# A change to a kernel

A Trainium2 kernel in raw Bass. Each change is traced through the code before it is run; then its result is given, and at the end why.

## The inputs

From the reference program:

~~~python
D_MODEL = 1024
BATCH = 1
SEQ = 256
DEPTH = 2
GRID_W = 64
CTX_LEN = 256
EPS = 1e-6
N_MOD = 6
SSD_HEADS = 16
SSD_HEAD_DIM = 64
SSD_INNER = SSD_HEADS * SSD_HEAD_DIM
SSD_GROUPS = 4
SSD_STATE = 128
SSD_CONV = 5
SSD_CHUNK = 128
SSD_BC = SSD_GROUPS * SSD_STATE
SSD_CONV_DIM = SSD_INNER + 2 * SSD_BC
SSD_STATE_COLS = SSD_CONV_DIM + 2 * SSD_HEADS
CF_CH = 1024
CF_KERNEL = 31
AB_IN = SSD_INNER + SSD_STATE_COLS + 2 * CF_CH
AB_OUT = SSD_INNER + CF_CH
HG_HEADS = 8
HG_DK = 128
HG_DV = D_MODEL // HG_HEADS
HG_KEY = HG_HEADS * HG_DK
HG_VAL = HG_HEADS * HG_DV
HG_CHUNK = 64
HG_IN = HG_KEY + 2 * HG_VAL + 2 * HG_KEY
N_EXPERTS = 16
N_EXPERT_GROUPS = 4
EXPERTS_PER_GROUP = N_EXPERTS // N_EXPERT_GROUPS
TOP_K = 2
D_EXPERT = 512
N_EVEN = (DEPTH + 1) // 2
N_ODD = DEPTH // 2
ROPE_THETA = 10000.0
NORM_EPS = 1e-6
NEG_INF = -1e30
TINY = 1e-30
D_FF = 2816
Q_BLOCK = 128
MLA_HEADS = 8
MLA_NOPE = 64
MLA_ROPE = 32
MLA_V = 64
MLA_Q_LORA = 256
MLA_KV_LORA = 128
GLA_HEADS = 4
def setup_inputs(seed=0):
    out = dict(first_inputs(seed))
    for name, value in second_inputs(seed + 1).items():
        if name != "x":
            out[name + "_2"] = value
    return out
def setup_inputs(seed=0):
    import zlib
    import numpy as np
    out = dict(_drawn_inputs(seed))
    spreads = {}
    factors = {'hg_lb': 4.181,
     'ffn_norm_2': 3.403,
     'mix_norm_2': 3.073,
     'mla_q_norm_2': 8.0,
     'mla_kv_norm_2': 8.0,
     'gla_b_a_2': 3.239,
     'gla_out_norm_2': 7.05,
     'nsa_pos_k_2': 8.0,
     'final_norm_2': 8.039,
     'nsa_pos_v_2': 8.0}
    for name, (base, spread) in spreads.items():
        noise = np.random.default_rng([zlib.crc32(name.encode()), seed]).standard_normal(out[name].shape)
        drawn = base * np.exp(spread * noise) if base else spread * noise
        out[name] = jnp.asarray(drawn.astype(out[name].dtype))
    for name, factor in factors.items():
        out[name] = (out[name] * factor).astype(out[name].dtype)
    return out
~~~

## The kernel

This version passes the check below. Parts that the changes do not touch are left out, as marked.

~~~python
from contextlib import ExitStack, contextmanager
import numpy as np
import concourse.bass as bass
from concourse import mybir
F32 = mybir.dt.float32
F32R = mybir.dt.float32r
U32 = mybir.dt.uint32
ALU = mybir.AluOpType
ACT = mybir.ActivationFunctionType
AX = mybir.AxisListType
P = 128
D = 1024
KD = D // P
SEQ = 256
TT = 2 * SEQ
NT = TT // P
# ... lines 17 to 45 left out
TWO_PI_PARTS = [6.28125]
# ... lines 47 to 58 left out
    def load(self, sp, area, after, sem=None):
# ... lines 60 to 69 left out
def stage(nc, names):
    handles = {name: nc.alloc_semaphore(name=f"{name}_{nc.next_id()}") for name in names.split()}
    with nc.Block() as block:
        yield block, handles
    nc.clear_and_free_semaphores(list(handles.values()))
    nc.all_engine_barrier()
# ... lines 76 to 83 left out
class Program:
    def __init__(self, nc, ctx, d, out):
        self.nc, self.ctx, self.d, self.out = nc, ctx, d, out
        sb = self.sb
        self.ring = Ring(nc, ctx)
        self.open_residual()
        self.H = sb(ctx, "normed", [P, KD, TT])
# ... lines 91 to 94 left out
        self.ps = ctx.enter_context(nc.psum_tensor("ps", [P, 8, 512], F32))
        self.eps = sb(ctx, "eps", [P, 1])
# ... lines 97 to 100 left out
    def sb(self, ctx, name, shape, dt=F32, side=None):
        return ctx.enter_context(self.nc.sbuf_tensor(f"{name}_{self.nc.next_id()}", shape, dt, side=side))
    def open_residual(self):
        self.residual = ExitStack()
        self.X = self.sb(self.residual, "residual", [P, KD, TT], F32, "right")
        self.R = self.X[:].rearrange("p k t -> p (k t)")[:, 0:2 * D].rearrange("p (t d) -> p t d", t=2)
    def v(self, name, i=0, n=1, p=P):
        c = VCOL[name] + i
        return self.vec[0:p, c:c + n]
    def c(self, name, n=P, p=P, off=0):
        c = CCOL[name] + off
        return self.cst[0:p, c:c + n]
# ... lines 113 to 152 left out
    def first_norm(self, xh, xl, scratch):
        nc, ring, ps, mod, d, cond, H, X = self.nc, self.ring, self.ps, self.mod, self.d, self.cond, self.H, self.X
        parts, rows, rstd = scratch[:, 0, 0:TT], scratch[:, 2:4, 0:512], scratch[:, 4, 0:8]
        diag = scratch[:, 1, 0:TT].rearrange("p (t n) -> p t n", t=NT)
        cols = [(c, slice(c * SEQ, (c + 1) * SEQ)) for c in range(2)]
        with stage(nc, "vec_in cst_in x_in eps_set cleared silu_done used rows_copied turned added scales act_squared dve_squared "
                       "summed copied totals rooted inverted diag_made spread over_rms act_h dve_h hi_done lo_done") as (block, s):
            @block.sync
            def _(sp):
                sp.dma_start(X[:].rearrange("p k t -> p (k t)"), d["x"]).then_inc(s["x_in"], 16)
                for area in "AB":
                    ring.load(sp, area, None)
                for i in range(3):
                    ring.load(sp, "AB"[i % 2], i + 1, s["used"])
                ring.load(sp, "C", None)
                ring.load(sp, "D", None)
                ring.load(sp, "B", 4, s["used"])
            @block.scalar
            def _(act):
# ... lines 172 to 176 left out
                def result(k):
                    act.wait_ge(s["over_rms"], k + 1)
                    act.wait_ge(s["scales"], k // 4 + 1)
                    for c, t in cols:
                        nc.scalar.activation(H[:, k, t], H[:, k, t], ACT.Identity, bias=self.m(0, 0, k, c),
                                             scale=self.scale_mod[:, 0, k, c:c + 1]).then_inc(s["act_h"], 1)
# ... lines 183 to 215 left out
            def _(dve):
# ... lines 217 to 232 left out
                def bias(q):
# ... lines 234 to 243 left out
                one = rstd.rearrange("p (t n) -> p t n", n=2)[:, :, 0:1]
                V.tensor_tensor(diag, self.c("ident").unsqueeze(1).to_broadcast([P, NT, P]), one.to_broadcast([P, NT, P]),
                                ALU.mult).then_inc(s["diag_made"], 1)
# ... lines 247 to 288 left out
                    last = nc.tensor.matmul(ps[32 * (k % 4):32 * (k % 4) + 32, 4, :], self.c("ones", 32), H[:, k, :],
                                            start=(k < 4), stop=(k >= 4))
# ... lines 291 to 294 left out
                    last = nc.tensor.matmul(ps[:, 5, 2 * t:2 * t + 2], parts[:, t * P:(t + 1) * P], self.c("ones", 2), start=True, stop=True)
# ... lines 296 to 300 left out
                    last = nc.tensor.matmul(ps[:, 6, t * P:(t + 1) * P], self.c("ones"), diag[:, t, :], start=True, stop=True)
# ... lines 302 to 318 left out
    def credit(self, engine, sem, column=1):
# ... lines 320 to 325 left out
    def rms_norm(self, src, dst, chunks, tokens, scale, shift=None, permuted=False, eps=None):
        nc, ps = self.nc, self.ps
# ... lines 328 to 330 left out
        with ExitStack() as ctx:
            sq = self.sb(ctx, "squares", [P, groups, tokens])
            parts = self.sb(ctx, "square_parts", [P, tokens])
            rstd = self.sb(ctx, "rstd", [P, 2 * nt])
            diag = self.sb(ctx, "rstd_diagonal", [P, nt, P])
            with stage(nc, "act_squared dve_squared summed copied totals rooted inverted diag_made spread scaled shifted") as (block, s):
                @block.scalar
                def _(act):
# ... lines 339 to 345 left out
                    nc.scalar.activation(rstd[:], ps[:, 1, 0:2 * nt], ACT.Sqrt, bias=self.eps[:, 0:1],
                                         scale=1.0 / (32 * chunks * P)).then_inc(s["rooted"], 1)
                    if shift is not None:
                        for k in range(chunks):
                            act.wait_ge(s["scaled"], (k + 1) * len(halves))
                            for c, t in halves:
                                nc.scalar.activation(dst(k, t), dst(k, t), ACT.Identity,
                                                     bias=shift(k, c)).then_inc(s["shifted"], 1)
# ... lines 354 to 358 left out
                        nc.tensor.matmul(ps[32 * j:32 * j + 32, 0, 0:tokens], self.c("ones", 32), sq[:, j, :],
                                         start=(k < groups), stop=(k >= chunks - groups)).then_inc(s["summed"], 1)
                    pe.wait_ge(s["copied"], 1)
                    for t in range(nt):
                        last = nc.tensor.matmul(ps[:, 1, 2 * t:2 * t + 2], parts[0:rows, t * P:(t + 1) * P], self.c("ones", 2, p=rows),
                                                start=True, stop=True)
# ... lines 365 to 367 left out
                        last = nc.tensor.matmul(ps[:, 2, t * P:(t + 1) * P], self.c("ones"), diag[:, t, :], start=True, stop=True)
                    last.then_inc(s["spread"], 1)
                @block.vector
                def _(dve):
# ... lines 372 to 379 left out
                    one = rstd[:].rearrange("p (t n) -> p t n", n=2)[:, :, 0:1]
                    nc.vector.tensor_tensor(diag[:], self.c("ident").unsqueeze(1).to_broadcast([P, nt, P]),
                                            one.to_broadcast([P, nt, P]), ALU.mult).then_inc(s["diag_made"], 1)
# ... lines 383 to 407 left out
    def out_projection(self, panels, kchunks, rhs, layer, tokens, permuted=False, scale=None):
        nc, ring, ps, X = self.nc, self.ring, self.ps, self.X
        per = 4096 // kchunks // P
        SLOTS, AHEAD, PK = 4, 3, 8
        parts = kchunks // PK
# ... lines 413 to 421 left out
        with ExitStack() as ctx:
# ... lines 423 to 426 left out
            with stage(nc, "x_hi x_lo hi_done lo_done pieces_used added") as (block, s):
# ... lines 428 to 443 left out
                def _(sp):
                    for i, area in enumerate(panels):
                        ring.load(sp, area, per * parts * (i + 1), s["lo_done"])
# ... lines 447 to 468 left out
                def _(dve):
# ... lines 470 to 475 left out
                    for k in range(kchunks):
                        dve.wait_ge(s["x_hi"], k + 1)
                        nc.vector.tensor_tensor(xl[:, k, :], rhs(k), xh[:, k, :].bitcast(F32), ALU.subtract).then_inc(s["x_lo"], 1)
# ... lines 479 to 499 left out
    def even_in(self, Z, XBC, U, dt_tok, LA):
        nc, ring, ps, H = self.nc, self.ring, self.ps, self.H
# ... lines 502 to 505 left out
        with ExitStack() as ctx:
# ... lines 507 to 547 left out
            with stage(nc, "hi_done lo_done pieces_used wdt_in rows_in act_read x_copied u_zeroed x_zeroed dt_sum dt_read gated "
# ... lines 549 to 603 left out
                def _(sp):
                    sp.dma_start(wdt[:].rearrange("p k n -> p (k n)"), self.d["w_dt"]).then_inc(s["wdt_in"], 16)
                    sp.dma_start(drow[:], self.d["ssd_rows"].partition_broadcast(P)).then_inc(s["rows_in"], 16)
                    for i, area in enumerate(areas):
                        for h in range(4):
                            ring.load(sp, "CD"[h % 2], 4 * i + h + 1, s["m_used"])
                        ring.load(sp, area, 8 * (i + 1), s["lo_done"])
                @block.scalar
                def _(act):
# ... lines 613 to 624 left out
                    def state_silu(c):
                        act.wait_ge(s["tap"], STATE_TAPS[c // 2][0] - 1 + c % 2)
                        nc.scalar.activation(XBC[:, c, :, 2:2 + SEQ], acc[:, c % 2, :].rearrange("p (s t) -> p s t", s=2),
                                             ACT.Silu).then_inc(s["xbc_out"], 1)
# ... lines 629 to 631 left out
                    for p in range(NPIECE):
# ... lines 633 to 637 left out
                        if p == 4:
                            act.wait_ge(s["rows_in"], 16)
                            nc.scalar.activation(aneg[:], drow[:, 32:64], ACT.Exp).then_inc(s["act_prep"], 1)
                            act.wait_ge(s["prep"], 1)
                            nc.scalar.activation(raw_dt, raw_dt, ACT.Exp).then_inc(s["act_prep"], 1)
                            act.wait_ge(s["act_prep"], 2)
                            nc.scalar.activation(raw_dt, raw_dt, ACT.Ln, bias=1.0).then_inc(s["act_prep"], 1)
# ... lines 645 to 656 left out
                        if half and n >= STATE:
                            act.wait_ge(ring.chunk_done, base + n + 1)
                            nc.scalar.activation(Z[:, n - STATE, :], ps[:, n % NB, :], ACT.Silu).then_inc(s["act_read"], 1)
# ... lines 660 to 667 left out
                def _(pool):
                    nc.gpsimd.memset(U[:], 0.0).then_inc(s["u_zeroed"], 1)
                    nc.gpsimd.memset(XBC[:], 0.0).then_inc(s["x_zeroed"], 1)
# ... lines 671 to 705 left out
                def _(dve):
                    link = chain(dve, s["small"])
                    taps = all_taps(dve)
                    def lo(p):
                        dve.wait_ge(s["hi_done"], p + 1)
                        nc.vector.tensor_tensor(wl[:, p % SLOTS, :].rearrange("p (k n) -> p k n", k=4), raw(p),
                                                wh[:, p % SLOTS, :].bitcast(F32).rearrange("p (k n) -> p k n", k=4),
                                                ALU.subtract).then_inc(s["lo_done"], 1)
# ... lines 714 to 716 left out
                    for p in range(NPIECE):
# ... lines 718 to 720 left out
                        if p == 3:
                            dve.wait_ge(s["dt_sum"], 1)
                            nc.vector.tensor_copy(dt_tok[:].rearrange("p t n -> p (t n)"), ps[:, TB, 0:128]).then_inc(s["dt_read"], 1)
                            dve.wait_ge(s["dt_read"], 1)
                            dve.wait_ge(s["rows_in"], 16)
                            link(nc.vector.tensor_tensor(raw_dt, dt_tok[:], drow[:, 0:32].unsqueeze(1).to_broadcast([P, NT, 32]), ALU.add))
# ... lines 727 to 729 left out
                        if p == 6:
                            dve.wait_ge(s["act_prep"], 3)
                            dve.wait_ge(s["prep"], 1)
                            nc.vector.tensor_tensor(dt_tok[:], mag, raw_dt, ALU.add).then_inc(s["prep"], 1)
                            dve.wait_ge(s["prep"], 2)
                            link(nc.vector.scalar_tensor_tensor(
                                out=LA[:], in0=dt_tok[:], scalar=-1.0, in1=aneg[:].unsqueeze(1).to_broadcast([P, NT, 32]),
# ... lines 737 to 752 left out
                        for m in range(dve_taps(p), dve_taps(p + 1)):
                            next(taps)
                    for _ in taps:
                        pass
                    self.add_bias(dve, FIRST + 19, ps[:, TB, 0:8], s["m_turned"], 20, s["m_added"])
                    dve.wait_ge(s["m_added"], 20)
                    for n in (1, 2, 3):
# ... lines 760 to 814 stand in the diff
        orders = [[2, 3, 0, 1], [3, 2, 1, 0]]
        steps = [(d, t) for d in range(2) for t in orders[d]]
        with ExitStack() as ctx:
            tok = self.sb(ctx, "xb_tokens", [P, NT, 12, P])
            acum = self.sb(ctx, "acum", [P, NT, 32])
# ... lines 820 to 866 stand in the diff
            Gm = self.sb(ctx, "cb_masked", [P, 512])
            E = self.sb(ctx, "decay", [P, 3, 512])
            EA = self.sb(ctx, "exp_acum", [P, 2, 512])
            with stage(nc, "cb_done gm_done xdt_done xw_done bcast_done diff_done relu_done exp_done ea_done "
                           "m_done cp_done y_sum y_added s_sum s_scaled s_done gated") as (block, s):
                units = [(i, g) for i in range(len(steps)) for g in range(4)]
# ... lines 873 to 875 left out
                def _(pe):
                    def cb(i):
# ... lines 878 to 880 left out
                        for g in range(4):
                            last = nc.tensor.matmul(ps[:, 6, g * P:(g + 1) * P], xbc(8 + g, t), xbc(12 + g, t), start=True, stop=True)
                        last.then_inc(s["cb_done"], 1)
                    def bcast(u):
# ... lines 885 to 887 left out
                        if u >= 2:
                            pe.wait_ge(s["diff_done"], u - 1)
                            pe.wait_ge(s["ea_done"], u - 1)
                        for h in range(4):
                            col = 16 * d + 4 * g + h
                            last = nc.tensor.matmul(ps[:, b, h * P:(h + 1) * P], LA[:, t, col:col + 1].to_broadcast([P, P]),
                                                    self.c(("upper", "lower")[d]), start=True, stop=True)
                        last.then_inc(s["bcast_done"], 1)
                    def outputs(u):
# ... lines 897 to 922 left out
                        nc.tensor.matmul(ps[:, sb_, 0:256], tok[:, t, 8 + g, :], xw[:, g * 256:(g + 1) * 256],
# ... lines 924 to 934 left out
                def _(dve):
                    def masked(i):
# ... lines 937 to 940 left out
                        nc.vector.tensor_tensor(Gm[:].rearrange("p (g t) -> p g t", g=4), ps[:, 6, :].rearrange("p (g t) -> p g t", g=4),
                                                self.c(("upper", "lower")[d]).unsqueeze(1).to_broadcast([P, 4, P]),
# ... lines 943 to 966 left out
                    def diff(u):
# ... lines 968 to 973 left out
                        nc.vector.tensor_tensor(E[:, u % 3, :].rearrange("p (h t) -> p h t", h=4), a,
                                                ps[:, banks(u)[0], :].rearrange("p (h t) -> p h t", h=4),
                                                ALU.subtract).then_inc(s["diff_done"], 1)
                    def weight(u):
                        i, g = units[u]
                        dve.wait_ge(s["exp_done"], u + 1)
# ... lines 980 to 984 left out
                    def add_y(u):
# ... lines 986 to 988 left out
                        y = Y[:, 2 * g:2 * g + 2, t * P:(t + 1) * P]
# ... lines 990 to 1010 left out
                def _(act):
                    for u in range(len(units)):
                        b = banks(u)[0]
                        act.wait_ge(s["diff_done"], u + 1)
                        nc.scalar.activation(E[:, u % 3, :], E[:, u % 3, :], ACT.Relu).then_inc(s["relu_done"], 1)
                        act.wait_ge(s["relu_done"], u + 1)
                        nc.scalar.activation(E[:, u % 3, :], E[:, u % 3, :], ACT.Exp, scale=-1.0).then_inc(s["exp_done"], 1)
# ... lines 1018 to 1020 left out
                        nc.scalar.activation(EA[:, u % 2, :], ps[:, b, :], ACT.Exp).then_inc(s["ea_done"], 1)
                @block.gpsimd
                def _(pool):
                    def gate(u):
# ... lines 1025 to 1027 left out
                        z = Z[:, 2 * g:2 * g + 2, t * P:(t + 1) * P]
                        nc.gpsimd.tensor_tensor(z, z, Y[:, 2 * g:2 * g + 2, t * P:(t + 1) * P], ALU.mult).then_inc(s["gated"], 1)
                    for u, (i, g) in enumerate(units):
# ... lines 1031 to 1033 left out
                        x = tok[:, t, 2 * g:2 * g + 2, :].rearrange("p c (h q) -> p (c h) q", h=2)
                        nc.gpsimd.tensor_tensor(xw[:, g * 256:(g + 1) * 256].rearrange("p (h q) -> p h q", q=64), x,
                                                wend[:, t, 16 * d + 4 * g:16 * d + 4 * g + 4].unsqueeze(2).to_broadcast([P, 4, 64]),
# ... lines 1037 to 1040 left out
                        nc.gpsimd.tensor_tensor(EA[:, u % 2, :].rearrange("p (h t) -> p h t", h=4),
                                                EA[:, u % 2, :].rearrange("p (h t) -> p h t", h=4),
                                                xbc(12 + g, t).unsqueeze(1).to_broadcast([P, 4, P]),
# ... lines 1044 to 1046 left out
    def even_mixer(self):
        with ExitStack() as ctx:
            Z = self.sb(ctx, "z", [P, KD, TT])
            with ExitStack() as middle:
                XBC = self.sb(middle, "xbc", [P, 16, 2, SEQ + 4])
                dt_tok = self.sb(middle, "dt", [P, NT, 32])
                LA = self.sb(middle, "log_decay", [P, NT, 32])
# ... lines 1054 to 1060 stand in the diff
            self.out_projection("ABAB", 16, lambda k: Z[:, k, :] if k < 8 else self.H[:, k - 8, :], 0, TT)
    def product(self, out, w_hi, w_lo, x_hi, x_lo, first, last):
        nc = self.nc
        nc.tensor.matmul(out, w_hi, x_hi, start=first, stop=False)
        nc.tensor.matmul(out, w_hi, x_lo, start=False, stop=False)
        return nc.tensor.matmul(out, w_lo, x_hi, start=False, stop=last)
    def experts(self, layer, tokens):
        nc, ring, ps, X, H, d = self.nc, self.ring, self.ps, self.X, self.H, self.d
# ... lines 1069 to 1090 left out
        with ExitStack() as ctx:
# ... lines 1092 to 1146 left out
            with stage(nc, names) as (block, s):
# ... lines 1148 to 1211 left out
                def _(pe):
# ... lines 1213 to 1227 left out
                    pe.wait_ge(s["parts_copied"], 1)
# ... lines 1229 to 1238 left out
                            last = nc.tensor.matmul(ps[:, RB, 16 * t:16 * t + 16], self.c("ones" if u < t else "upper_x"),
                                                    mask[:, u, :], start=(u == 0), stop=(u == min(t, nt - 1)))
# ... lines 1241 to 1263 left out
                            last = nc.tensor.transpose(ps[:, HB, c * P:(c + 1) * P], hid[:, c * P:(c + 1) * P], self.c("ident"))
# ... lines 1265 to 1307 left out
                def _(act):
# ... lines 1309 to 1330 left out
                    def silu(i):
# ... lines 1332 to 1334 left out
                        nc.scalar.activation(sg[:], ps[:, GB, :], ACT.Silu).then_inc(s["silu_done"], 1)
# ... lines 1336 to 1509 left out
    def expert_pairs(self, layer, tokens):
        nc, ring, ps, X, H, d = self.nc, self.ring, self.ps, self.X, self.H, self.d
        nt = tokens // P
        R = 64
# ... lines 1514 to 1696 left out
                            last = nc.tensor.matmul(ps[:, RB, 16 * t:16 * t + 16], self.c("ones" if u < t else "upper_x"),
                                                    mask[:, u, :], start=(u == 0), stop=(u == min(t, nt - 1)))
# ... lines 1699 to 1721 left out
                            last = nc.tensor.transpose(ps[:, HB, c * P:(c + 1) * P], hid[:, c * P:(c + 1) * P], self.c("ident"))
# ... lines 1723 to 1925 left out
        nc, ring, ps, H = self.nc, self.ring, self.ps, self.H
# ... lines 1927 to 1942 left out
                def _(sp):
                    sp.dma_start(rows[:].rearrange("p l n -> p (l n)"), self.d["lb_rows"].partition_broadcast(P)).then_inc(s["rows_in"], 16)
                    for i, area in enumerate(areas):
                        ring.load(sp, area, KD * (i + 1), s["lo_done"])
# ... lines 1947 to 2059 left out
            def _(act):
                for t in range(NT):
                    nc.scalar.activation(LF[:, t, :], K[:, t, :], ACT.Ln).then_inc(s["ln_done"], 1)
            @block.vector
            def _(dve):
                for t in range(NT):
                    dve.wait_ge(s["ln_done"], t + 1)
                    nc.vector.tensor_scalar(K[:, t, :], K[:, t, :], -1.0, 1.0, ALU.mult, ALU.add).then_inc(s["k_done"], 1)
    def recurrence(self, units, lf, kt, kall, q, v, v2, mids, out, context):
        nc, ps, H = self.nc, self.ps, self.H
# ... lines 2070 to 2104 left out
                            nc.tensor.matmul(ps[:, KX, first * P:(first + 1) * P], self.c("ones"), lf(u, second), start=False, stop=True)
# ... lines 2106 to 2111 left out
                            last = nc.tensor.transpose(ps[:, KT, t * P:(t + 1) * P], kt(u, t), self.c("ident"))
# ... lines 2113 to 2245 left out
    def head_norm_gate(self, O, pairs, scale, G):
        nc, ps = self.nc, self.ps
        with ExitStack() as ctx:
            sq = self.sb(ctx, "head_squares", [P, pairs, 2 * SEQ])
            diag = self.sb(ctx, "head_rstd_diagonal", [P, pairs, 4, P])
            rstd = self.sb(ctx, "head_rstd", [P, 4 * pairs, 2])
            with stage(nc, "squared totals rooted inverted diag_made spread scaled gated") as (block, s):
                @block.scalar
                def _(act):
                    for j in range(pairs):
                        nc.scalar.activation(sq[:, j, :].rearrange("p (h t) -> p h t", h=2), O(j), ACT.Square).then_inc(s["squared"], 1)
                    act.wait_ge(s["totals"], 1)
                    nc.scalar.activation(rstd[:].rearrange("p i n -> p (i n)"), ps[:, 7, 0:8 * pairs], ACT.Sqrt,
                                         bias=self.eps[:, 0:1], scale=1.0 / P).then_inc(s["rooted"], 1)
# ... lines 2260 to 2264 left out
                            last = nc.tensor.matmul(ps[:, 7, 8 * j + 2 * i:8 * j + 2 * i + 2], sq[:, j, i * P:(i + 1) * P], self.c("ones", 2),
                                                    start=True, stop=True)
# ... lines 2267 to 2270 left out
                            last = nc.tensor.matmul(ps[:, j, i * P:(i + 1) * P], self.c("ones"), diag[:, j, i, :], start=True, stop=True)
# ... lines 2272 to 2278 left out
                        nc.vector.tensor_tensor(diag[:, j], self.c("ident").unsqueeze(1).to_broadcast([P, 4, P]),
                                                rstd[:, 4 * j:4 * j + 4, 0:1].to_broadcast([P, 4, P]), ALU.mult).then_inc(s["diag_made"], 1)
# ... lines 2281 to 2308 left out
        nc, ps, X, R = self.nc, self.ps, self.X, self.R
# ... lines 2310 to 2312 left out
            ssq = self.sb(ctx, "square_sums", [P, 2, 2])
            rstd = self.sb(ctx, "rstd", [P, 2])
            with stage(nc, "gain_in turned squared summed rooted inverted normed") as (block, s):
                @block.sync
                def _(sp):
                    sp.dma_start(grow[:], self.d["final_rows"][0].partition_broadcast(P)).then_inc(s["gain_in"], 16)
                @block.tensor
                def _(pe):
                    for t in range(2):
                        for half in range(2):
                            for k in range(4):
                                last = nc.tensor.transpose(ps[:, 2 * t + half, k * P:(k + 1) * P],
                                                           X[:, 4 * half + k, t * P:(t + 1) * P], self.c("ident"))
                            last.then_inc(s["turned"], 1)
                @block.scalar
                def _(act):
                    for n in range(4):
                        act.wait_ge(s["turned"], n + 1)
                        if n:
                            act.wait_ge(s["squared"], n)
                        nc.scalar.activation(sq[:], ps[:, n, :], ACT.Square, accum_out=ssq[:, n // 2, n % 2:n % 2 + 1]).then_inc(s["squared"], 1)
                    act.wait_ge(s["summed"], 1)
                    nc.scalar.activation(rstd[:], rstd[:], ACT.Sqrt, bias=self.eps[:, 0:1], scale=1.0 / D).then_inc(s["rooted"], 1)
# ... lines 2336 to 2338 left out
                    nc.vector.tensor_tensor(rstd[:], ssq[:, :, 0], ssq[:, :, 1], ALU.add).then_inc(s["summed"], 1)
# ... lines 2340 to 2349 left out
        nc, ps, R, H = self.nc, self.ps, self.R, self.H
        with ExitStack() as ctx:
            sq = self.sb(ctx, "squares", [P, 2, D])
            ssq = self.sb(ctx, "square_sums", [P, 2])
            rstd = self.sb(ctx, "rstd", [P, 2])
# ... lines 2355 to 2368 left out
                def _(pe):
                    for k in range(KD):
                        for t in range(2):
                            if k == 0:
                                pe.wait_ge(s["diag_made"], t + 1)
                            last = nc.tensor.matmul(ps[:, k, t * P:(t + 1) * P], R[:, t, k * P:(k + 1) * P], diag[:, t, :], start=True, stop=True)
                        last.then_inc(s["turned"], 1)
                @block.vector
                def _(dve):
                    for t in range(2):
                        dve.wait_ge(s["rooted"], t + 1)
                        nc.vector.reciprocal(rstd[:, t:t + 1], rstd[:, t:t + 1]).then_inc(s["inverted"], 1)
                        dve.wait_ge(s["inverted"], t + 1)
                        nc.vector.tensor_scalar(diag[:, t, :], self.c("ident"), rstd[:, t:t + 1], None, ALU.mult).then_inc(s["diag_made"], 1)
                    for k in range(1, KD, 2):
                        dve.wait_ge(s["turned"], k + 1)
                        nc.vector.tensor_scalar(H[:, k, 0:SEQ], ps[:, k, 0:SEQ], gain(k), None, ALU.mult).then_inc(s["dve_out"], 1)
    def row_projection(self, panels, rhs):
        nc, ring, ps, R = self.nc, self.ring, self.ps, self.R
# ... lines 2388 to 2398 left out
                def _(sp):
                    for i, area in enumerate(panels):
                        ring.load(sp, area, 4 * (i + 1), s["lo_done"])
# ... lines 2402 to 2449 left out
        nc, ring, ps, R = self.nc, self.ring, self.ps, self.R
# ... lines 2451 to 2477 left out
            ssq = self.sb(ctx, "square_sums", [P, 2])
            rstd = self.sb(ctx, "rstd", [P, 2])
# ... lines 2480 to 2483 left out
                def _(sp):
                    for m, (kind, b, j) in enumerate(order):
                        if j == (3 if kind == "GU" else 1):
                            ring.load(sp, area_of(kind, b), m + 1, s["lo_done"])
# ... lines 2488 to 2491 left out
                            last = nc.tensor.transpose(ps[:, k, t * P:(t + 1) * P], R[:, t, k * P:(k + 1) * P], self.c("ident"))
# ... lines 2493 to 2623 left out
    def attention(self, n, nb, queries, keys, values, scale, out, compressed=None, gates=None):
        nc, ps = self.nc, self.ps
# ... lines 2626 to 2752 left out
                        V.tensor_tensor(DG[:, b3], self.c("ident").unsqueeze(1).to_broadcast([P, 2 * nb, P]),
                                        tt.unsqueeze(2).to_broadcast([P, 2 * nb, P]), ALU.mult).then_inc(s["scaled"], 1)
# ... lines 2755 to 2842 left out
        nc, ring, ps, H, d = self.nc, self.ring, self.ps, self.H, self.d
# ... lines 2844 to 2885 left out
                def _(sp):
                    sp.dma_start(pos[:], d["positions"].partition_broadcast(P)).then_inc(s["pos_in"], 16)
                    sp.dma_start(a2[:], d["w_a2"]).then_inc(s["loaded"], 16)
                    sp.dma_start(ba[:], d["gla_ba"].partition_broadcast(P)).then_inc(s["loaded"], 16)
                    sp.dma_start(uq[:].rearrange("p k n -> p (k n)"), d["w_uq"]).then_inc(s["loaded"], 16)
                    sp.dma_start(uk[:], d["w_uk"]).then_inc(s["loaded"], 16)
                    sp.dma_start(uv[:], d["w_uv"]).then_inc(s["loaded"], 16)
                    for i, area in enumerate(areas):
                        ring.load(sp, area, 2 * KD * (i + 1), s["lo_done"])
# ... lines 2895 to 3140 left out
                def _(pool):
                    for c in range(4):
                        x = Q[:, 2 * c:2 * c + 2, :]
                        pool.wait_ge(s["swapped"], c + 1)
                        pool.wait_ge(s["sines"], 2)
                        nc.gpsimd.tensor_tensor(x, x, wide(cos[:]), ALU.mult).then_inc(s["cos_done"], 1)
                        pool.wait_ge(s["cos_done"], c + 1)
                        pool.wait_ge(s["sin_done"], c + 1)
                        nc.gpsimd.tensor_tensor(x, x, part[:, c % 2], ALU.add).then_inc(s["rotated"], 1)
        ring.used["B"] += 2
        ring.used["A"] += 2
    def hybrid_mixer(self):
        H = self.H
# ... lines 3154 to 3234 left out
                def _(sp):
                    sp.dma_start(pos[:], d["positions"].partition_broadcast(P)).then_inc(s["pos_in"], 16)
                    sp.dma_start(wg[:].rearrange("p k n -> p (k n)"), d["nsa_g"]).then_inc(s["wg_in"], 16)
                    sp.dma_start(W1[:].rearrange("p b n -> p (b n)"), d["cmp_w1"]).then_inc(s["w_in"], 16)
                    sp.dma_start(W2[:].rearrange("p b n -> p (b n)"), d["cmp_w2"]).then_inc(s["w_in"], 16)
                    for i, area in enumerate(areas):
                        ring.load(sp, area, 2 * KD * (i + 1), s["lo_done"])
                    sp.wait_ge(s["w_in"], 32)
# ... lines 3243 to 3427 left out
                def _(act):
                    act.wait_ge(s["hidden"], 1)
                    nc.scalar.activation(rows[:], ps[:, 0, 0:P], ACT.Silu).then_inc(s["silu_done"], 1)
                    act.wait_ge(s["turned"], 1)
                    nc.scalar.activation(hid[:], ps[:, 1, 0:P], ACT.Copy).then_inc(s["hid_copied"], 1)
                    act.wait_ge(s["v_sum"], 1)
                    act.wait_ge(s["vc_zero"], 1)
                    nc.scalar.activation(VC[0:NC, :, :].rearrange("p g n -> p (g n)"), ps[0:NC, 3, 0:256], ACT.Copy).then_inc(s["hid_copied"], 1)
# ... lines 3436 to 3458 left out
                def _(sp):
                    sp.dma_start(grow[:], self.d["final_rows"][1].partition_broadcast(P)).then_inc(s["gain_in"], 16)
                    for t in range(2):
                        sp.wait_ge(s["normed"], t + 1)
                        sp.dma_start(self.out[t * P:(t + 1) * P, :], out[:, t, :]).then_inc(s["stored"], 16)
                    sp.wait_ge(s["stored"], 32)
                @block.scalar
                def _(act):
                    for t in range(2):
                        nc.scalar.activation(sq[:, t, :], R[:, t, :], ACT.Square, accum_out=ssq[:, t:t + 1]).then_inc(s["squared"], 1)
                    for t in range(2):
                        act.wait_ge(s["squared"], t + 1)
                        nc.scalar.activation(rstd[:, t:t + 1], ssq[:, t:t + 1], ACT.Sqrt, bias=self.eps[:, 0:1],
                                             scale=1.0 / D).then_inc(s["rooted"], 1)
                @block.vector
                def _(dve):
                    for t in range(2):
                        dve.wait_ge(s["rooted"], t + 1)
                        nc.vector.reciprocal(rstd[:, t:t + 1], rstd[:, t:t + 1]).then_inc(s["inverted"], 1)
                        dve.wait_ge(s["inverted"], t + 1)
                        dve.wait_ge(s["gain_in"], 16)
                        nc.vector.scalar_tensor_tensor(out=out[:, t, :], in0=R[:, t, :], scalar=rstd[:, t:t + 1], in1=grow[:],
                                                       op0=ALU.mult, op1=ALU.mult).then_inc(s["normed"], 1)
# ... lines 3482 to 3484 left out
            def _(sp):
                sp.dma_start(self.out, self.X[:].rearrange("p k t -> p (k t)")).then_inc(s["stored"], 16)
                sp.wait_ge(s["stored"], 16)
# ... lines 3488 to 3669 left out
~~~

## The check

Each version is built for the chip and then run in the instruction-level simulator with its race detector on. The run must end, and the outputs must be finite and agree with the reference within bounds. A version can fail by a data race, a semaphore race, a deadlock, NaN or inf, wrong values, a read of memory that it has not written, or a refusal by the build. The simulator fills memory that was never written with NaN and refuses most reads of bytes that still belong to an earlier tile. The race detector takes semaphore waits and drains, with what follows from them, as order. Queue order serves between TensorE's matmuls and transposes, except in the row-tile case below; on another engine it does not order a compute instruction's write after an earlier compute instruction's read, whatever the distance. It also counts as data races, when nothing orders them, two engines on one PSUM bank and 32-partition quadrant, reads included; two matmuls from different row tiles of one tiling mode into one bank and quadrant; and two Pool instructions in which different Q7 cores both read or both write the same 16 partitions, the cores being counted from each operand's start partition. A wait on an engine's compute instruction covers its earlier compute instructions. Most reads of SBUF or PSUM bytes last written under another tensor's name are refused, padding included.

## Change 1, to the kernel above

~~~diff
--- before.py
+++ after.py
@@ -760,55 +760,8 @@
                         self.norm_scale(n).then_inc(s["m_scaled"], 1)
         ring.chunks += 40
         self.open_residual()
-    def layer_norm_silu(self):
+    def ssd(self, Z, XBC, dt_tok, LA):
         nc, ps, H = self.nc, self.ps, self.H
-        with ExitStack() as ctx:
-            sq = self.sb(ctx, "ln_squares", [P, 2, TT])
-            root = self.sb(ctx, "ln_root", [P, TT])
-            mean = self.sb(ctx, "ln_mean", [P, TT])
-            with stage(nc, "summed mean_done centred squared varied rooted inverted scaled done x_in") as (block, s):
-                @block.sync
-                def _(sp):
-                    sp.dma_start(self.X[:].rearrange("p k t -> p (k t)"), self.d["x"]).then_inc(s["x_in"], 16)
-                    sp.wait_ge(s["x_in"], 16)
-                @block.tensor
-                def _(pe):
-                    for k in range(KD):
-                        last = nc.tensor.matmul(ps[:, 0, :], self.c("ones"), H[:, k, :], start=(k == 0), stop=(k == KD - 1))
-                    last.then_inc(s["summed"], 1)
-                    for k in range(KD):
-                        pe.wait_ge(s["squared"], k + 1)
-                        nc.tensor.matmul(ps[:, 1, :], self.c("ones"), sq[:, k % 2, :], start=(k == 0),
-                                         stop=(k == KD - 1)).then_inc(s["varied"], 1)
-                @block.vector
-                def _(dve):
-                    dve.wait_ge(s["summed"], 1)
-                    nc.vector.tensor_scalar(mean[:], ps[:, 0, :], 1.0 / D, None, ALU.mult).then_inc(s["mean_done"], 1)
-                    dve.wait_ge(s["mean_done"], 1)
-                    for k in range(KD):
-                        nc.vector.tensor_tensor(H[:, k, :], H[:, k, :], mean[:], ALU.subtract).then_inc(s["centred"], 1)
-                    dve.wait_ge(s["rooted"], 1)
-                    nc.vector.reciprocal(root[:], root[:]).then_inc(s["inverted"], 1)
-                    dve.wait_ge(s["inverted"], 1)
-                    dve.wait_ge(s["centred"], KD)
-                    for k in range(KD):
-                        nc.vector.scalar_tensor_tensor(out=H[:, k, :], in0=H[:, k, :], scalar=self.v("cf_lng", k),
-                                                       in1=root[:], op0=ALU.mult, op1=ALU.mult).then_inc(s["scaled"], 1)
-                @block.scalar
-                def _(act):
-                    for k in range(KD):
-                        act.wait_ge(s["centred"], k + 1)
-                        if k >= 2:
-                            act.wait_ge(s["varied"], k - 1)
-                        nc.scalar.activation(sq[:, k % 2, :], H[:, k, :], ACT.Square).then_inc(s["squared"], 1)
-                    act.wait_ge(s["varied"], KD)
-                    nc.scalar.activation(root[:], ps[:, 1, :], ACT.Sqrt, bias=self.eps[:, 0:1],
-                                         scale=1.0 / D).then_inc(s["rooted"], 1)
-                    for k in range(KD):
-                        act.wait_ge(s["scaled"], k + 1)
-                        nc.scalar.activation(H[:, k, :], H[:, k, :], ACT.Silu, bias=self.v("cf_lnb", k)).then_inc(s["done"], 1)
-    def ssd(self, Z, XBC, dt_tok, LA):
-        nc, ps = self.nc, self.ps
         H16 = 16
         def xbc(c, tile, p0=0, p1=P):
             return XBC[p0:p1, c, tile // 2, 2 + (tile % 2) * P:2 + (tile % 2) * P + P]
@@ -820,47 +773,135 @@
             eend = self.sb(ctx, "exp_end", [P, NT, 32])
             wend = self.sb(ctx, "w_end", [P, NT, 32])
             Y = self.sb(ctx, "y", [P, KD, TT])
-            with stage(nc, "transposed copied act_copied sums acum_done diff_done exp_done w_done yinit") as (block, s):
-                @block.tensor
-                def _(pe):
-                    for i in range(12):
-                        if i >= 4:
-                            pe.wait_ge(s["copied"] if i % 2 == 0 else s["act_copied"], (i - 4) // 2 + 1)
+            with ExitStack() as early:
+                sq = self.sb(early, "ln_squares", [P, 4, TT])
+                parts = self.sb(early, "ln_parts", [P, TT])
+                mean = self.sb(early, "ln_mean", [P, TT])
+                rstd = self.sb(early, "ln_rstd", [P, 2 * NT])
+                diag = self.sb(early, "ln_diagonal", [P, NT, P])
+                with stage(nc, "x_in transposed copied act_copied la_sums acum_done diff_done exp_done w_done yinit act_yinit summed parts_copied "
+                               "mean_sum mean_done centred squared square_sums totals rooted inverted diag_made spread scaled done") as (block, s):
+                    def tok_from(i):
+                        return tok[:, :, i, :], ps[:, 4 + i % 4, :].rearrange("p (t c) -> p t c", t=NT)
+                    @block.sync
+                    def _(sp):
+                        sp.dma_start(self.X[:].rearrange("p k t -> p (k t)"), self.d["x"]).then_inc(s["x_in"], 16)
+                        sp.wait_ge(s["x_in"], 16)
+                    @block.tensor
+                    def _(pe):
+                        def transposes(i):
+                            if i >= 4:
+                                pe.wait_ge(s["copied"] if i % 2 == 0 else s["act_copied"], (i - 4) // 2 + 1)
+                            for t in range(NT):
+                                last = nc.tensor.transpose(ps[:, 4 + i % 4, t * P:(t + 1) * P], xbc(i, t), self.c("ident"))
+                            last.then_inc(s["transposed"], 1)
+                        for k in range(KD):
+                            last = nc.tensor.matmul(ps[32 * (k % 4):32 * (k % 4) + 32, 0, :], self.c("ones", 32), H[:, k, :],
+                                                    start=(k < 4), stop=(k >= 4))
+                        last.then_inc(s["summed"], 1)
+                        transposes(0)
+                        pe.wait_ge(s["parts_copied"], 1)
+                        nc.tensor.matmul(ps[:, 1, :], self.c("ones"), parts[:], start=True, stop=True).then_inc(s["mean_sum"], 1)
+                        for i in range(1, 4):
+                            transposes(i)
                         for t in range(NT):
-                            last = nc.tensor.transpose(ps[:, i % 4, t * P:(t + 1) * P], xbc(i, t), self.c("ident"))
-                        last.then_inc(s["transposed"], 1)
-                    for t in range(NT):
-                        nc.tensor.matmul(ps[:, 4, 32 * t:32 * t + 16], self.c("upper"), LA[:, t, 0:16], start=True, stop=True)
-                        nc.tensor.matmul(ps[:, 4, 32 * t + 16:32 * t + 32], self.c("lower"), LA[:, t, 16:32], start=True, stop=True)
-                    for t in range(NT):
-                        last = nc.tensor.matmul(ps[:, 5, 32 * t:32 * t + 32], self.c("ones"), LA[:, t, :], start=True, stop=True)
-                    last.then_inc(s["sums"], 1)
-                @block.vector
-                def _(dve):
-                    for i in range(0, 12, 2):
-                        dve.wait_ge(s["transposed"], i + 1)
-                        nc.vector.tensor_copy(tok[:, :, i, :], ps[:, i % 4, :].rearrange("p (t c) -> p t c", t=NT)).then_inc(s["copied"], 1)
-                    dve.wait_ge(s["sums"], 1)
-                    nc.vector.tensor_copy(acum[:].rearrange("p t n -> p (t n)"), ps[:, 4, 0:128]).then_inc(s["acum_done"], 1)
-                    dve.wait_ge(s["acum_done"], 1)
-                    dve.wait_ge(s["exp_done"], 1)
-                    nc.vector.tensor_tensor(wend[:].rearrange("p t n -> p (t n)"), ps[:, 5, 0:128],
-                                            acum[:].rearrange("p t n -> p (t n)"), ALU.subtract).then_inc(s["diff_done"], 1)
-                    dve.wait_ge(s["exp_done"], 2)
-                    nc.vector.tensor_tensor(wend[:], wend[:], dt_tok[:], ALU.mult).then_inc(s["w_done"], 1)
-                    for k in range(KD):
-                        nc.vector.tensor_scalar(Y[:, k, :].rearrange("p (s t) -> p s t", s=2), XBC[:, k, :, 2:2 + SEQ],
-                                                self.v("d_skip", k), None, ALU.mult).then_inc(s["yinit"], 1)
-                @block.scalar
-                def _(act):
-                    for i in range(1, 12, 2):
-                        act.wait_ge(s["transposed"], i + 1)
-                        nc.scalar.activation(tok[:, :, i, :], ps[:, i % 4, :].rearrange("p (t c) -> p t c", t=NT),
-                                             ACT.Copy).then_inc(s["act_copied"], 1)
-                    act.wait_ge(s["sums"], 1)
-                    nc.scalar.activation(eend[:].rearrange("p t n -> p (t n)"), ps[:, 5, 0:128], ACT.Exp).then_inc(s["exp_done"], 1)
-                    act.wait_ge(s["diff_done"], 1)
-                    nc.scalar.activation(wend[:], wend[:], ACT.Exp).then_inc(s["exp_done"], 1)
+                            nc.tensor.matmul(ps[:, 3, 32 * t:32 * t + 16], self.c("upper"), LA[:, t, 0:16], start=True, stop=True)
+                            nc.tensor.matmul(ps[:, 3, 32 * t + 16:32 * t + 32], self.c("lower"), LA[:, t, 16:32], start=True, stop=True)
+                        for t in range(NT):
+                            last = nc.tensor.matmul(ps[:, 3, 128 + 32 * t:160 + 32 * t], self.c("ones"), LA[:, t, :], start=True, stop=True)
+                        last.then_inc(s["la_sums"], 1)
+                        for k in range(KD):
+                            pe.wait_ge(s["squared"], k + 1)
+                            nc.tensor.matmul(ps[32 * (k % 4):32 * (k % 4) + 32, 2, :], self.c("ones", 32), sq[:, k % 4, :],
+                                             start=(k < 4), stop=(k >= 4)).then_inc(s["square_sums"], 1)
+                            transposes(4 + k)
+                        pe.wait_ge(s["parts_copied"], 2)
+                        for t in range(NT):
+                            last = nc.tensor.matmul(ps[:, 1, 2 * t:2 * t + 2], parts[:, t * P:(t + 1) * P], self.c("ones", 2), start=True, stop=True)
+                        last.then_inc(s["totals"], 1)
+                        pe.wait_ge(s["diag_made"], 1)
+                        for t in range(NT):
+                            last = nc.tensor.matmul(ps[:, 0, t * P:(t + 1) * P], self.c("ones"), diag[:, t, :], start=True, stop=True)
+                        last.then_inc(s["spread"], 1)
+                    @block.vector
+                    def _(dve):
+                        V = nc.vector
+                        def copy(i):
+                            dve.wait_ge(s["transposed"], i + 1)
+                            V.tensor_copy(*tok_from(i)).then_inc(s["copied"], 1)
+                        copy(0)
+                        dve.wait_ge(s["mean_sum"], 1)
+                        V.tensor_scalar(mean[:], ps[:, 1, :], 1.0 / (32 * D), None, ALU.mult).then_inc(s["mean_done"], 1)
+                        dve.wait_ge(s["mean_done"], 1)
+                        for k in range(KD):
+                            V.tensor_tensor(H[:, k, :], H[:, k, :], mean[:], ALU.subtract).then_inc(s["centred"], 1)
+                            if k == 1:
+                                copy(2)
+                            if k == 3:
+                                dve.wait_ge(s["la_sums"], 1)
+                                V.tensor_copy(acum[:].rearrange("p t n -> p (t n)"), ps[:, 3, 0:128]).then_inc(s["acum_done"], 1)
+                            if k == 6:
+                                dve.wait_ge(s["acum_done"], 1)
+                                dve.wait_ge(s["exp_done"], 1)
+                                V.tensor_tensor(wend[:].rearrange("p t n -> p (t n)"), ps[:, 3, 128:256],
+                                                acum[:].rearrange("p t n -> p (t n)"), ALU.subtract).then_inc(s["diff_done"], 1)
+                            if k in (5, 7):
+                                copy(k - 1)
+                        dve.wait_ge(s["exp_done"], 2)
+                        V.tensor_tensor(wend[:], wend[:], dt_tok[:], ALU.mult).then_inc(s["w_done"], 1)
+                        copy(8)
+                        copy(10)
+                        dve.wait_ge(s["rooted"], 1)
+                        V.reciprocal(rstd[:], rstd[:]).then_inc(s["inverted"], 1)
+                        dve.wait_ge(s["inverted"], 1)
+                        one = rstd[:].rearrange("p (t n) -> p t n", n=2)[:, :, 0:1]
+                        V.tensor_tensor(diag[:], self.c("ident").unsqueeze(1).to_broadcast([P, NT, P]), one.to_broadcast([P, NT, P]),
+                                        ALU.mult).then_inc(s["diag_made"], 1)
+                        for k in range(2):
+                            V.tensor_scalar(Y[:, k, :].rearrange("p (s t) -> p s t", s=2), XBC[:, k, :, 2:2 + SEQ],
+                                            self.v("d_skip", k), None, ALU.mult).then_inc(s["yinit"], 1)
+                        dve.wait_ge(s["spread"], 1)
+                        dve.wait_ge(s["centred"], KD)
+                        for k in range(KD):
+                            V.scalar_tensor_tensor(out=H[:, k, :], in0=H[:, k, :], scalar=self.v("cf_lng", k), in1=ps[:, 0, :],
+                                                   op0=ALU.mult, op1=ALU.mult).then_inc(s["scaled"], 1)
+                    @block.scalar
+                    def _(act):
+                        def copy(i):
+                            act.wait_ge(s["transposed"], i + 1)
+                            nc.scalar.activation(*tok_from(i), ACT.Copy).then_inc(s["act_copied"], 1)
+                        def skip(k):
+                            nc.scalar.activation(Y[:, k, :].rearrange("p (s t) -> p s t", s=2), XBC[:, k, :, 2:2 + SEQ], ACT.Copy,
+                                                 scale=self.v("d_skip", k)).then_inc(s["act_yinit"], 1)
+                        act.wait_ge(s["summed"], 1)
+                        nc.scalar.activation(parts[:], ps[:, 0, :], ACT.Copy).then_inc(s["parts_copied"], 1)
+                        copy(1)
+                        copy(3)
+                        for k in range(KD):
+                            act.wait_ge(s["centred"], k + 1)
+                            if k >= 4:
+                                act.wait_ge(s["square_sums"], k - 3)
+                            nc.scalar.activation(sq[:, k % 4, :], H[:, k, :], ACT.Square).then_inc(s["squared"], 1)
+                            if k == 4:
+                                act.wait_ge(s["acum_done"], 1)
+                                nc.scalar.activation(eend[:].rearrange("p t n -> p (t n)"), ps[:, 3, 128:256], ACT.Exp).then_inc(s["exp_done"], 1)
+                            if k == 7:
+                                act.wait_ge(s["diff_done"], 1)
+                                nc.scalar.activation(wend[:], wend[:], ACT.Exp).then_inc(s["exp_done"], 1)
+                            if k in (3, 5):
+                                copy(k + 2)
+                        act.wait_ge(s["square_sums"], KD)
+                        act.wait_ge(s["mean_sum"], 1)
+                        nc.scalar.activation(parts[:], ps[:, 2, :], ACT.Copy).then_inc(s["parts_copied"], 1)
+                        copy(9)
+                        act.wait_ge(s["totals"], 1)
+                        nc.scalar.activation(rstd[:], ps[:, 1, 0:2 * NT], ACT.Sqrt, bias=self.eps[:, 0:1], scale=1.0 / (32 * D)).then_inc(s["rooted"], 1)
+                        copy(11)
+                        for k in range(2, KD):
+                            skip(k)
+                        for k in range(KD):
+                            act.wait_ge(s["scaled"], k + 1)
+                            nc.scalar.activation(H[:, k, :], H[:, k, :], ACT.Silu, bias=self.v("cf_lnb", k)).then_inc(s["done"], 1)
             S = self.sb(ctx, "state", [P, 1024])
             xdt = self.sb(ctx, "x_dt", [P, 1024])
             xw = self.sb(ctx, "x_w", [P, 1024])
@@ -1054,7 +1095,6 @@
                 with ExitStack() as inner:
                     U = self.sb(inner, "u", [P, KD, 752])
                     self.even_in(Z, XBC, U, dt_tok, LA)
-                self.layer_norm_silu()
                 self.ssd(Z, XBC, dt_tok, LA)
             z = lambda k, t: Z[:, k, t]
             self.rms_norm(z, z, KD, TT, lambda k, c: self.v("ssd_g", k))
~~~

### Trace

1. Hunks in order.
 - Hunk 1 removes `layer_norm_silu` with its stage, including the load of `self.X`; `ssd` now also binds `H`.
 - Hunk 2 replaces the first stage of `ssd`. An inner `early` stack adds `sq` [P,4,512], `parts`, `mean`, `rstd` and `diag`. PSUM use becomes bank 0 (column sums, then the rstd spread), bank 1 (mean, then totals), bank 2 (square sums), bank 3 (both decay sums) and banks 4-7 (transposes). There are 25 semaphores.
 - Hunk 3 drops the call in `even_mixer`.

2. Removed waits. The removed block waited on its own stage semaphores. `sp.wait_ge(s["x_in"], 16)` is kept in the new stage. `H` is finished by `done` increments that the stage end closes with a barrier: the `Block` ends before `nc.all_engine_barrier()`. `H` is next read by `out_projection`, after that point.

3. Space. `sq` is 8192 bytes per partition, `parts` 2048, `mean` 2048, `rstd` 32 and `diag` 2048, which is 14368 in all. They are freed before `S`, `xdt`, `xw` (4096 each), `Gm` (2048), `E` (6144) and `EA` (4096) are allocated, 24576 in the same place. The new peak is below one that already fits with X allocated. The later tensors also lie over other tensors' old bytes in the passing version, so any stale read there would not be new.

4. Arithmetic. `ps[32 * (k % 4):..., 0, :]` receives chunk k through a [P,32] block of ones. Quadrant j therefore holds chunks j and j+4 summed over 128 partitions, on 32 identical rows. Summing all 128 rows of `parts` gives 32 times the total, and `1.0 / (32 * D)` matches in both the mean and the Sqrt. `totals` puts each token on a partition in two equal columns; `one` takes the first, `diag` places it on the diagonal, and ones @ diag broadcasts 1/std to every partition. `scaled` multiplies by gain and that row, then Silu adds the bias, as before. Values agree apart from rounding.

5. Accumulation flags. `start=(k < 4), stop=(k >= 4)`: k = 0..3 each start a different quadrant and k = 4..7 add to it. The Trainium skill's PSUM page states that the clear covers the bank and the written quadrants only, so one quadrant's start leaves its neighbours alone. The transposes between square-sum matmuls go to banks 4-7. These matmuls contract over all 128 partitions, so they differ in column tile and not in row tile. Bank 3's pieces are complete single matmuls in disjoint columns.

6. Transpose slots. Is a bank overwritten before its copy? `transposes(4)` (bank 4) waits `copied` >= 1, which is copy 0. `transposes(7)` waits `act_copied` >= 2, which is copy 3. `transposes(10)` waits `copied` >= 4: DVE copies in order 0, 2, 4, 6, so that is copy 6 from bank 6. `transposes(11)` waits `act_copied` >= 4: ACT copies 1, 3, 5, 7, so that is copy 7 from bank 7. All match.

7. Deadlock, first trips. PE: sums, transpose 0, then `parts_copied` 1, which ACT gives after `summed`. After `mean_sum`, transposes 1-3 and `la_sums` need nothing more. DVE passes copy 0 and `mean_sum`, centres k = 0 and 1, copies 2, centres 2 and 3, and gets `la_sums`. ACT's copies 1 and 3 need `transposed` 2 and 4, both available.

8. Middle trips. ACT k=3 then `copy(5)` needs `transposed` 6: PE k=1 needs `squared` 2 and `act_copied` 1. ACT k=4 needs `centred` 5, `square_sums` 1 and `acum_done` 1 (DVE k=3). DVE k=5 then `copy(4)` needs `transposed` 5, from PE k=0. DVE k=6 waits `exp_done` 1, from ACT k=4. ACT's `copy(7)` needs `transposed` 8: PE k=3, with `squared` 4, `copied` 2 and `act_copied` 2. None loops back.

9. Last trips. DVE k=7 copies 6 on `transposed` 7. ACT k=7 needs `centred` 8, `square_sums` 4 and `diff_done` 1, then gives `exp_done` 2. PE k=6 needs copy 6 and k=7 needs copy 7, both earlier on their queues. DVE multiplies `wend` and copies 8 and 10 (`transposed` 11). ACT takes `square_sums` 8, writes `parts`, copies 9, and takes `totals`. `rooted` leads to `diag_made`, `spread`, `scaled` and the final Silu. `copy(11)` needs PE k=7 only. The stage ends.

10. Reuse of banks 0 to 3. Bank 0: ACT's read gives `parts_copied` 1, which PE takes before the spread. Bank 1: does DVE's mean read precede `totals`? PE waits `parts_copied` 2, after `square_sums` 8, after `squared`, after `centred`, after DVE's own `mean_done` wait. Bank 2 is read only after `square_sums` 8. Bank 3: DVE reads for `acum`; ACT reads after `acum_done`; DVE reads again after `exp_done` 1. The two readers cannot meet.

11. SBUF reuse. `sq` slot 0 at k=4 waits `square_sums` >= 1, and k=7 waits >= 4: the matmul of the replaced slot. The second write of `parts` has `mean_sum` before it. `H`: the first centring follows `mean_sum`, which covers the earlier column-sum matmuls. `scaled` has `dve.wait_ge(s["centred"], KD)` for DVE's own accesses, and `spread` reaches back through PE to `squared` 8 for ACT's reads. ACT's in-place Silu waits `scaled`.

12. `wend` and `rstd`. `wend` goes DVE, `diff_done`, ACT, `exp_done` 2, DVE. `rstd` goes ACT, `rooted`, DVE, `inverted`, DVE. The `Y` chunks 0-1 (DVE) and 2-7 (ACT) are disjoint, and `XBC` is only read.

13. Semaphores. Each new counter is incremented by one engine, in queue order; `yinit` is split from `act_yinit`. No wait can be met by a foreign increment.

14. Operand rules. `scalar_tensor_tensor` reads one PSUM tensor, `ps[:, 0, :]`, with `H` in SBUF; the `wend` subtract likewise. Pool does nothing here. Does ACT.Copy take a [P,1] `scale`? The skill's ScalarE page gives scale as an immediate or a per-partition pointer for ACTIVATE, and mentions special operand handling for Copy without forbidding a scale. Some doubt remains there.

15. Forecast: no fault was found. The riskiest new access is the in-place rescaling of `H` with bank 0 reused for the spread; `dve.wait_ge(s["spread"], 1)` together with `dve.wait_ge(s["centred"], KD)` closes it. The residual risk is the builder's treatment of Copy with a pointer scale. The version should pass.

Verdict before the run: it passes the check (chance of passing: 88 in 100).

### Result

The version passed the check.

## Why change 1 passed

A near version failed with a data race:

~~~text
PsumBankConflict: PSUM bank conflict (core 0): Activation READ(ps) and the earlier DVE READ(ps) both use PSUM bank 3, partitions 0-31, and nothing orders them: the earlier instruction is DVE instruction #508 and engine Activation is only synchronized with DVE instructions through #500.
Prior Instruction I-3371 : DVE TensorCopy wait:S[la_sums_3225]>=1 out=[dt.float32@acum_3212_set:[[128, 128], [1, 128]]] in=[dt.float32@ps_set+1536:[[4096, 128], [1, 128]]]  update:S[acum_done_3226]++1
[cut]
~~~

From that version to this one:

~~~diff
--- before.py
+++ after.py
@@ -841,5 +841,5 @@
                                 dve.wait_ge(s["la_sums"], 1)
                                 V.tensor_copy(acum[:].rearrange("p t n -> p (t n)"), ps[:, 3, 0:128]).then_inc(s["acum_done"], 1)
-                            if k == 4:
+                            if k == 6:
                                 dve.wait_ge(s["acum_done"], 1)
                                 dve.wait_ge(s["exp_done"], 1)
@@ -878,6 +878,4 @@
                         copy(1)
                         copy(3)
-                        act.wait_ge(s["la_sums"], 1)
-                        nc.scalar.activation(eend[:].rearrange("p t n -> p (t n)"), ps[:, 3, 128:256], ACT.Exp).then_inc(s["exp_done"], 1)
                         for k in range(KD):
                             act.wait_ge(s["centred"], k + 1)
@@ -885,5 +883,8 @@
                                 act.wait_ge(s["square_sums"], k - 3)
                             nc.scalar.activation(sq[:, k % 4, :], H[:, k, :], ACT.Square).then_inc(s["squared"], 1)
-                            if k == 6:
+                            if k == 4:
+                                act.wait_ge(s["acum_done"], 1)
+                                nc.scalar.activation(eend[:].rearrange("p t n -> p (t n)"), ps[:, 3, 128:256], ACT.Exp).then_inc(s["exp_done"], 1)
+                            if k == 7:
                                 act.wait_ge(s["diff_done"], 1)
                                 nc.scalar.activation(wend[:], wend[:], ACT.Exp).then_inc(s["exp_done"], 1)
~~~

The riskiest place is PSUM bank 3, now holding both decay sums. DVE copies `ps[:, 3, 0:128]` into `acum` and ACT takes the exponential of `ps[:, 3, 128:256]`. The columns are disjoint, but the check counts two engines on one bank and 32-partition quadrant as a race, reads included, and the Trainium skill's PSUM page says the same of the chip.

In this version ACT runs `act.wait_ge(s["acum_done"], 1)` before the exponential, so DVE's copy has finished. DVE's later subtraction from the same bank follows `dve.wait_ge(s["exp_done"], 1)`. The order is DVE, ACT, DVE.

The near version had ACT wait only for `la_sums`, which PE increments once its matmuls into bank 3 are done; DVE's copy waited for the same value. That ordered both readers after PE and neither after the other. The message names the DVE TensorCopy with `wait:S[la_sums_3225]>=1` and an Activation read of bank 3, with Activation synchronized only through DVE #500 while the copy is #508. The Activation's own line is cut, but the `eend` exponential is ACT's only read of bank 3 in this stage.

The added wait on `acum_done` closes this. The move to k == 4 also orders the two reads: there ACT first waits `centred` >= 5, and DVE gives that increment after its copy at k == 3, so the wait covers the copy. The wait on `acum_done` states the order directly and does not depend on the placement.

The trace in hindsight. Step 10 decided it: "DVE reads for `acum`; ACT reads after `acum_done`; DVE reads again after `exp_done` 1" is the ordering whose absence failed the near version. Steps 6 to 9 recount correctly, `copied` >= 4 for transpose 10 and `square_sums` 4 for ACT at k=7 among them. Step 14's doubt about Copy with a [P,1] `scale` is settled for the build and the simulator; it is not run on a chip. Step 15 named the `H` rescaling and bank 0 as riskiest; the near run points to bank 3, which step 10 had already closed. Step 3's space argument rested partly on a peak that is not fully printed.

To carry over. When a change packs two results into one PSUM bank that VectorE and ScalarE both read, check that one reader waits on the other reader's semaphore, directly or through another engine that has waited on it; a shared wait on the producing matmul does not order the two reads, even at disjoint columns.
